# A change to a kernel

A Trainium2 kernel in Tile. Each change is traced through the code before it is run; then its result is given, and at the end why.

## The inputs

From the reference program:

~~~python
D_MODEL = 2048
BATCH = 1
SEQ = 256
DEPTH = 1
DEC_BATCH = 8
DEC_SEQ = 4
PAST_LEN = 2048
PAGE_SIZE = 128
N_MEM = 256
EPS = 1e-6
D_INNER = D_MODEL
SSD_HEAD_DIM = 64
SSD_HEADS = D_INNER // SSD_HEAD_DIM
D_STATE = 128
N_GROUPS = 4
HEADS_PER_GROUP = SSD_HEADS // N_GROUPS
SSD_CONV = 4
CONV_DIM = D_INNER + 2 * N_GROUPS * D_STATE
SSD_CHUNK = 128
GLA_HEADS = 4
GLA_KEY_DIM = D_MODEL // 2
GLA_VAL_DIM = D_MODEL
GLA_HEAD_K = GLA_KEY_DIM // GLA_HEADS
GLA_HEAD_V = GLA_VAL_DIM // GLA_HEADS
GATE_RANK = 16
GATE_TAU = 16.0
GLA_CHUNK = 64
CROSS_HEADS = 4
CROSS_HEAD_DIM = D_MODEL // CROSS_HEADS
FFN_DIM = 5632
FFN_CONV = 3
IN_SIZES = (D_INNER, CONV_DIM, SSD_HEADS, GLA_KEY_DIM, GLA_KEY_DIM, GLA_VAL_DIM, GLA_VAL_DIM, GATE_RANK, D_MODEL, D_MODEL)
IN_DIM = D_INNER + CONV_DIM + SSD_HEADS + 2 * GLA_KEY_DIM + 2 * GLA_VAL_DIM + GATE_RANK + 2 * D_MODEL
kernel_name = "hybrid_ssd_gla_memx_convffn_step"
~~~

The reference program's inputs, by name, type and shape:

~~~text
x_prompt: float32 [1, 256, 2048]
x_sample: float32 [8, 4, 2048]
cache_mem_k: float32 [8, 256, 4, 512]
cache_mem_v: float32 [8, 256, 4, 512]
state_ssd_conv: float32 [8, 3, 3072]
state_ssd: float32 [8, 32, 64, 128]
state_gla: float32 [8, 4, 256, 512]
state_ffn_conv: float32 [8, 2, 11264]
mem_prompt: float32 [1, 256, 2048]
norm_mix: float32 [2048]
w_in: float32 [2048, 15408]
ssd_conv_w: float32 [4, 3072]
ssd_conv_b: float32 [3072]
ssd_dt_bias: float32 [32]
ssd_A_log: float32 [32]
ssd_D: float32 [32]
ssd_norm: float32 [2048]
w_ssd_out: float32 [2048, 2048]
w_gla_gate: float32 [16, 1024]
b_gla_gate: float32 [1024]
gla_norm: float32 [512]
w_gla_out: float32 [2048, 2048]
w_mix_out: float32 [2048, 2048]
norm_cross: float32 [2048]
norm_mem: float32 [2048]
w_cq: float32 [2048, 2048]
w_ck: float32 [2048, 2048]
w_cv: float32 [2048, 2048]
w_co: float32 [2048, 2048]
norm_ffn: float32 [2048]
w_up: float32 [2048, 11264]
ffn_conv_w: float32 [3, 11264]
ffn_conv_b: float32 [11264]
w_down: float32 [5632, 2048]
norm_final: float32 [2048]
~~~

## The kernel

This version passes the check below. Parts that the changes do not touch are left out, as marked.

~~~python
# ... lines 1 to 4 stand in the diff
from concourse._compat import with_exitstack
from concourse.masks import make_identity
F32 = mybir.dt.float32
F32R = mybir.dt.float32r
I32 = mybir.dt.int32
ACT = mybir.ActivationFunctionType
ALU = mybir.AluOpType
AX = mybir.AxisListType
PSUM = bass.MemoryType.PSUM
P = 128
D = 2048
KT = D // P
SEQ = 256
NB = 8
NL = 4
NS = NB * NL
T = SEQ + NS
# ... lines 22 to 34 left out
def hybrid_step(ctx: ExitStack, tc: tile.TileContext, I: dict, O: list):
    nc = tc.nc
    (y_p, y_s, o_pconv, o_pssd, o_pgla, o_pffn, o_pmk, o_pmv, o_sconv, o_sssd, o_sgla, o_sffn) = O
    V, S, G = nc.vector, nc.scalar, nc.gpsimd
    MM, TR = nc.tensor.matmul, nc.tensor.transpose
    def pool(name, bufs=1, **kw):
# ... lines 41 to 46 left out
    def acc_tile():
        return ps.tile([P, 512], F32, tag="acc", bufs=4, name="acc")
    def mm_tile():
        return ps.tile([P, 512], F32, tag="mm", bufs=3, name="mm")
    def la_tile():
        return ps.tile([P, 512], F32, tag="la", bufs=1, name="la")
    ident = const.tile([P, P], F32, name="ident")
    make_identity(nc, ident)
    ones = const.tile([P, P], F32, name="ones")
    V.memset(ones, 1.0)
# ... lines 57 to 60 left out
    V.tensor_tensor(fold4, ident[:, 0:NS], ident[:, NS:2 * NS], ALU.add)
    for q in (2, 3):
        V.tensor_tensor(fold4, fold4, ident[:, q * NS:(q + 1) * NS], ALU.add)
# ... lines 64 to 74 left out
    last_lo = [None]
# ... lines 76 to 79 left out
        last_lo[0] = V.tensor_tensor(lo, raw, hi, ALU.subtract)
# ... lines 81 to 83 left out
    def later(n, fn):
        due.append((loads_done[0] + n, fn))
        due.sort(key=lambda x: x[0])
# ... lines 87 to 103 left out
    def proj_w(load, ncol, X, nk, cons, N=T):
        nt = (ncol + P - 1) // P
        accs = [acc_tile() for _ in range(nt)]
        for k0 in range(0, nk, 4):
            kn = min(4, nk - k0)
            raw = load(k0, kn)
            for s0 in range(0, kn, 2):
                hi, lo = wsplit(raw[:, s0:s0 + 2, :])
                for j in range(nt):
                    m = min(P, ncol - j * P)
                    a = accs[j][0:m, 0:N]
                    cs = slice(j * P, j * P + m)
                    for k in range(2):
                        xh, xl = X(k0 + s0 + k)
                        MM(a, hi[:, k, cs], xh, start=(k0 + s0 + k == 0), stop=False)
                        MM(a, hi[:, k, cs], xl, start=False, stop=False)
                    for k in range(2):
                        xh, xl = X(k0 + s0 + k)
                        MM(a, lo[:, k, cs], xh, start=False, stop=(k0 + s0 + k == nk - 1))
# ... lines 123 to 127 left out
    def proj(w, c0, ncol, X, nk, cons, row0=0):
        def load(k0, kn):
            return wload(w[row0 + k0 * P:row0 + (k0 + kn) * P, c0:c0 + ncol].rearrange("(k p) n -> p k n", p=P))
        return proj_w(load, ncol, X, nk, cons)
    def run(*gens):
        for g in gens:
            for _ in g:
                pass
    def chain(*gens):
        for g in gens:
            yield from g
    def weave(main, bg, n_main, n_bg):
        done = 0
        for i, _ in enumerate(main):
            while done < (i + 1) * n_bg // n_main:
                if next(bg, STOP) is STOP:
                    break
                done += 1
        run(bg)
    def split_from(hi, lo, src, scale):
        S.activation(hi, src, ACT.Identity, scale=scale)
        V.scalar_tensor_tensor(lo, src, scale, hi, ALU.mult, ALU.subtract)
    def split(hi, lo, src):
        S.copy(hi, src)
        V.tensor_tensor(lo, src, hi, ALU.subtract)
    def diag(blk, src):
        f = blk.rearrange("p b t -> p (b t)")
        V.tensor_copy(bass.AP(f.tensor, f.offset, [list(f.ap[0]), [NS + NL, NB], [1, NL]]),
                      src.rearrange("p (b l) -> p b l", l=NL))
# ... lines 157 to 160 left out
    def halves(alloc, name):
        ts = [alloc(f"{name}{i}") for i in range(2)]
        def at(k, n=None):
            t, o = ts[k // 8], k % 8
            if n is None:
                return t[:, o, :], t[:, 8 + o, :]
            return t[:, o:o + n, :], t[:, 8 + o:8 + o + n, :]
# ... lines 168 to 176 stand in the diff
        return a
    def rstd_from(pl, ssq, n, four=False):
        r = pl.tile([P, T], F32, tag="rstd", bufs=1, name="rstd")
        S.activation(r, ssq, ACT.Ln, scale=1.0 / n, bias=epsc[:, 1:2] if four else epsc[:, 0:1])
        S.activation(r, r, ACT.Exp, scale=-0.5)
        return r
# ... lines 183 to 185 left out
    G.affine_select(causal, ones, pattern=[[1, P]], compare_op=ALU.is_ge, fill=0.0, base=0, channel_multiplier=-1)
# ... lines 187 to 189 left out
    bsel = p1.tile([NS, NB, NL], F32, name="bsel")
    G.affine_select(bsel, ones[0:NS, 0:NS], pattern=[[-4, NB], [0, NL]], compare_op=ALU.is_ge, fill=0.0, base=0,
                    channel_multiplier=1)
    G.affine_select(bsel, bsel, pattern=[[4, NB], [0, NL]], compare_op=ALU.is_ge, fill=0.0, base=3, channel_multiplier=-1)
    bmask = p1.tile([P, NB], F32, name="bmask")
# ... lines 195 to 207 left out
    elcol = p1.tile([P, KT, NB], F32, name="elcol")
    scst = p1.tile([P, 24, 24], F32, name="scst")
    rg = p1.tile([P, 4], F32, name="rg")
    cdm = p1.tile([P, NB, NS], F32, name="cdm")
# ... lines 212 to 214 left out
    qdm = p1.tile([P, 2, NB, NS], F32, name="qdm")
    for z in (cdm, att, ats, atsl.bitcast(F32), qdm, lr3.bitcast(F32), gw3.bitcast(F32), dtbd):
        G.memset(z, 0.0)
# ... lines 218 to 225 left out
    X = halves(bigr, "xn")
    with pool("p0") as p0:
# ... lines 228 to 230 left out
        V.tensor_copy(bsel_rep, bsel.rearrange("p b l -> p (b l)").unsqueeze(1).to_broadcast([NS, 4, NS]))
        bsel_rep = bsel_rep.rearrange("p r t -> p (r t)")
        smask = p0.tile([NS, NS], F32, name="smask")
        G.affine_select(smask, causal[0:NS, 0:NS], pattern=[[-4, NB], [0, NL]], compare_op=ALU.is_ge, fill=0.0, base=0,
                        channel_multiplier=1)
        irep = p0.tile([NS, 4, NS], F32, name="irep")
        V.tensor_copy(irep, ident[0:NS, 0:NS].unsqueeze(1).to_broadcast([NS, 4, NS]))
        gm_f = p0.tile([P, P], F32, name="gm_f")
        G.affine_select(gm_f, causal, pattern=[[-64, 2], [0, 64]], compare_op=ALU.is_ge, fill=0.0, base=0,
                        channel_multiplier=1)
        V.tensor_copy(gmask, gm_f)
        vrow = p0.tile([P, P], F32, name="vrow")
        mrow = p0.tile([KT, P], F32, name="mrow")
        mt = p0.tile([P, 2, D], F32, tag="rows", name="mt")
# ... lines 245 to 250 stand in the diff
        def mem_prep(k):
# ... lines 252 to 257 stand in the diff
            n = r.shape[1]
            v = p0.tile([P, 3], F32, tag="rv", bufs=2, name="rv")[:, 0:n]
            q = p0.tile([P, 3], F32, tag="rq", bufs=2, name="rq")[:, 0:n]
            V.tensor_scalar(v, r, 1.0 / D, EPS, ALU.mult, ALU.add)
            last_root[0] = S.activation(r, v, ACT.Sqrt)
            V.reciprocal(r, r)
# ... lines 264 to 267 left out
        mrs = p0.tile([P, 2], F32, name="mrs")
        def mem_proj(w, hd, dst, prep=None):
            def feed():
                for k0 in range(0, KT, 2):
                    src = w[k0 * P:(k0 + 2) * P, 512 * hd:512 * hd + 512].rearrange("(k p) n -> p k n", p=P)
                    if prep is not None and k0 == 0:
# ... lines 274 to 280 stand in the diff
                        mem_load(nc.sync, 256 * k0, 256 * k0 + 512)
                        if k0 == 4:
                            mem_load(nc.sync, 1536, 2048)
                    for k in range(2):
                        if prep is not None:
                            prep(k0 + k)
# ... lines 287 to 297 stand in the diff
                    MM(accs[m], mn_hi[:, kk, ms_], hi[:, 0, :], start=(kk == 0), stop=False)
                    MM(accs[m], mn_lo[:, kk, ms_], hi[:, 0, :], start=False, stop=False)
                for m in range(2):
                    ms_ = slice(m * P, (m + 1) * P)
                    MM(accs[m], mn_hi[:, kk, ms_], lo[:, 0, :], start=False, stop=(kk == KT - 1))
                yield
            if prep is not None:
                V.tensor_reduce(mrs, mss, AX.X, ALU.add)
                root(mrs)
            t = p0.tile([P, 2, 512], F32, tag="mp", bufs=2, name="mp")
            for m in range(2):
# ... lines 309 to 318 stand in the diff
                i, q = kk // 2 % 2, kk // 4
                S.activation(sq, mt[:, i, q * 512:(q + 1) * 512], ACT.Square, accum_out=mss[:, i, q:q + 1])
        with tc.manual_schedule(engines={mybir.EngineType.PE, mybir.EngineType.Activation, mybir.EngineType.DVE,
                                        mybir.EngineType.SP}):
            wm = mm_tile()
            for _ in range(8):
                MM(wm[:, 0:P], ones, ones, start=True, stop=True)
            run(mem_proj(I["w_ck"], 0, o_pmk, prep_mem))
        xp = p0.tile([P, 2, D], F32, tag="rows", name="xp")
        xs = p0.tile([P, D], F32, name="xs")
        G.memset(xs, 0.0)
        xts = [xp[:, 0, :], xp[:, 1, :], xs]
        G.dma_start(out=dtb, in_=I["ssd_dt_bias"].unsqueeze(1))
        G.dma_start(out=alog, in_=I["ssd_A_log"].unsqueeze(1))
        r = 0
        for nm, n in names:
            G.dma_start(out=vrow[r:r + n, :], in_=I[nm].rearrange("(t p) -> t p", p=P))
            vofs[nm] = (r, n)
            r += n
        crow = p0.tile([96, P], F32, name="crow")
        G.dma_start(out=crow, in_=I["ssd_conv_w"].rearrange("k (t p) -> (k t) p", p=P))
        drow = p0.tile([P, 2 * KT], F32, name="drow")
        G.dma_start(out=drow, in_=I["ssd_D"].unsqueeze(0).to_broadcast([P, 2 * KT]))
        srow = p0.tile([96, 6, P], F32, name="srow")
        for q in range(6):
# ... lines 344 to 359 stand in the diff
            a = mm_tile()
            TR(a[:, 0:r], vrow[0:r, :], ident[0:r, 0:r])
            TR(a[:, 128:224], crow, ident[0:96, 0:96])
            yield
            V.tensor_copy(vcol[:, 0:r], a[:, 0:r])
            V.tensor_scalar(scw, a[:, 128:224], 0.5, None, ALU.mult)
# ... lines 366 to 373 left out
            for i in range(3):
                V.tensor_scalar(dg[:, i, :], ident, ss[:, i:i + 1], None, ALU.mult)
            yield
            a = mm_tile()
            MM(a[:, 0:T], ones, dg.rearrange("p c t -> p (c t)")[:, 0:T], start=True, stop=True)
            V.tensor_copy(rtok, a[:, 0:T])
        rtok = p0.tile([P, T], F32, name="rtok")
        def x_prep():
            gx = vec("norm_mix")
            for k in range(KT):
                a = mm_tile()
                for i, xt in enumerate(xts):
                    TR(a[:, i * P:(i + 1) * P], xt[:, k * P:(k + 1) * P], ident)
                if k % 2 == 0:
                    xf = p0.tile([P, 2, T], F32, tag="xf", bufs=3, name="xf")
                S.copy(xf[:, k % 2, :], a[:, 0:T])
# ... lines 390 to 393 left out
                split_from(*X(k), xr, gx[:, k:k + 1])
                yield
            for q in range(2):
                a = mm_tile()
                for i in range(3):
                    TR(a[:, i * 96:(i + 1) * 96], srow[:, 3 * q + i, :], ident[0:96, 0:96])
# ... lines 400 to 402 left out
            MM(a[:, 0:NB], bsel_rep, ident[0:NS, 0:NS].rearrange("p (b l) -> p b l", l=NL)[:, :, 0], start=True, stop=True)
            V.tensor_copy(bmask, a[:, 0:NB])
# ... lines 405 to 408 left out
        weave(mem_proj(I["w_cv"], 0, o_pmv), x_norm(), KT, 18)
        weave(chain(mem_proj(I["w_ck"], 1, o_pmk), mem_proj(I["w_cv"], 1, o_pmv)), x_prep(), 2 * KT - 2, 19)
# ... lines 411 to 496 left out
    pa = pa_cm.__enter__()
    def a4(name):
        return pa.tile([P, 4, T], F32, tag="a4", bufs=4, name=name)
    def b2(name):
        return pa.tile([P, 512], F32, tag="b2", bufs=10, name=name)
    def r2(name):
        return pa.tile([P, 512], F32R, tag="r2", bufs=3, name=name)
    def c4(shape, name):
        return pa.tile(shape, F32, tag="c4", bufs=6, name=name)
    def e2(name):
        return pa.tile([P, 2, T], F32, tag="e2", bufs=7, name=name)
    def th_tile():
        return pa.tile([P, T], F32, tag="th", bufs=2, name="th")
# ... lines 510 to 524 left out
        S.activation(out, a, ACT.Identity, scale=scw[:, 72 + ct:73 + ct], bias=vcol[:, cb_o + ct:cb_o + ct + 1])
# ... lines 526 to 543 left out
        S.activation(th, a, ACT.Tanh, scale=0.5)
# ... lines 545 to 550 left out
    def stack_r(dst, src):
        S.copy(dst, src)
        for q in (1, 3):
            rows = slice(q * NS, (q + 1) * NS)
# ... lines 555 to 559 left out
    def ssd_proj(g, out):
        xsT = a4("xsT")
        cache = pa.tile([P, 1, 27, 4], F32, tag="cache", bufs=2, name="cache")
        for j2 in range(2):
# ... lines 564 to 567 left out
        late.append(lambda cache=cache: conv_cache(cache, 512 * g))
        if g % 2 == 0:
            bcp = [e2("bc") for _ in range(2)]
            cache = pa.tile([P, 2, 27, 2], F32, tag="cache", bufs=2, name="cache")
# ... lines 572 to 579 left out
        for j2 in range(2):
# ... lines 581 to 588 left out
    def ssd_scan(g, xsT, sz):
# ... lines 590 to 658 left out
        for u in range(3):
            if u < 2:
                m = c4([P, 4, SEQ], "m")
                ea = b2("ea").rearrange("p (r n) -> p r n", n=P)
                for w in range(2):
                    ab, rr = abs_[2 * u + w], slice(2 * w, 2 * w + 2)
                    for r in range(2):
                        h = h0 + 4 * u + 2 * w + r
                        for c in range(2):
                            S.activation(m[:, 2 * w + r, c * P:(c + 1) * P], ab[:, r, c * P:(c + 1) * P], ACT.Relu,
                                         scale=-1.0, bias=tokc[:, c, 32 + h:33 + h])
# ... lines 670 to 678 left out
            if prev is not None:
                uu, pm, pea = prev
                a = mm_tile()
                for w in range(2):
                    o = w * SEQ
                    for s in range(3):
                        for e in range(2):
                            q = 2 * w + e
                            hs = slice((4 * uu + q) * 64, (4 * uu + q + 1) * 64)
                            rows = slice(64 * e, 64 * e + 64)
# ... lines 689 to 707 left out
        S.activation(mss, mss, ACT.Exp, scale=-1.0)
# ... lines 709 to 732 left out
        for q in range(NB // 2):
            sin = sins[q]
            if q % 2 == 0:
                bblk = r2("bblk").rearrange("p (b n) -> p b n", n=P)
                V.tensor_tensor(bblk, bst.unsqueeze(1).to_broadcast([P, 4, P]),
                                bmask[:, 2 * q:2 * q + 4].unsqueeze(2).to_broadcast([P, 4, P]), ALU.mult)
            for e in range(2):
                a = mm_tile()
                for t in range(4):
                    TR(a[:, t * P:(t + 1) * P], sin[:, e, t * P:(t + 1) * P], ident)
                st = b2("st")
                S.copy(st, a)
                sts.append(st)
# ... lines 746 to 762 left out
            for e in range(2):
                later(2, lambda q=q, e=e: nc.sync.dma_start(
                    out=o_sssd[2 * q + e, h0:h0 + 8].rearrange("(t e) x n -> (e x) t n", e=2),
                    in_=sins[q][:, e, :].rearrange("p (t n) -> p t n", n=P)))
        ys = b2("ys")
        V.tensor_tensor(heads(ys), heads(ysi[0]), hb(eas[:, h0:h0 + 8], P), ALU.mult)
        for r in range(2):
            q, c = slice(NS * r, NS * r + NS), slice(256 * r, 256 * r + 256)
            V.tensor_tensor(ys[q, c], ys[q, c], ysa[0][q, c], ALU.add)
        us = b2("us").rearrange("p (t l) -> p t l", l=P)[:, :, 0:NS]
        V.tensor_tensor(us, xsT[:, :, SEQ:T], dcol[:, 4 * g:4 * g + 4].unsqueeze(2).to_broadcast([P, 4, NS]), ALU.mult)
# ... lines 774 to 780 left out
        acc = pa.tile([P, T], F32, tag="sq", bufs=1, name="sqa")
        for t in range(4):
            if t == 0:
                S.activation(acc, sz[:, t, :], ACT.Square)
            else:
                s = th_tile()
                S.activation(s, sz[:, t, :], ACT.Square)
                V.tensor_tensor(acc, acc, s, ALU.add)
        yield
# ... lines 790 to 796 stand in the diff
        if n % 2 == 0:
            pairs.append(big.tile([P, KT, T], F32R, tag="bigf", bufs=1, name="un"))
        un = pairs[-1][:, 8 * (n % 2):8 * (n % 2) + 8, :]
        for t in range(4):
            V.tensor_tensor(u[:, t, :], u[:, t, :], rstd, ALU.mult)
# ... lines 802 to 804 left out
        fin.append(un)
    def mo_tile(name):
        return pa.tile([P, 2, T], F32, tag="mo", bufs=4, name=name)
    def out_proj(n, take, j2s=range(KT // 2)):
        w = I["w_ssd_out"] if n < 2 else I["w_gla_out"]
        for j2 in j2s:
            yield from proj(w, 256 * j2, 256, paired(pairs[n]), 8, take(j2), row0=1024 * (n % 2))
    def to_dram(dst, j2, fn):
        m = []
        def cons(j, a):
            if j == 0:
                m.append(mo_tile("mo"))
# ... lines 817 to 820 left out
    def gate(o, dst, j2s):
        for j2 in j2s:
            yield from proj(I["w_in"], o + 256 * j2, 256, X, KT,
                            to_dram(dst, j2, lambda m, a: S.activation(m, a, ACT.Tanh, scale=0.5)))
    def first_half(n, dst):
        return out_proj(n, lambda j2: to_dram(dst, j2, lambda m, a: S.copy(m, a)))
    def gated_a():
        got = []
        def load(j2):
# ... lines 830 to 832 left out
            got.append(ts)
        for j2 in range(2):
            later(1 + j2, lambda j2=j2: load(j2))
        def take(j2):
            def cons(j, a):
                m, g = got[j2]
                V.tensor_tensor(m[:, j, :], a, m[:, j, :], ALU.add)
                V.scalar_tensor_tensor(m[:, j, :], g[:, j, :], 1.0, m[:, j, :], ALU.add, ALU.mult)
                if j == 1:
                    later(2, lambda: nc.sync.dma_start(out=mg_d[:, 2 * j2:2 * j2 + 2, :], in_=m))
                    if j2 + 2 < KT // 2:
                        later(3, lambda: load(j2 + 2))
            return cons
        return out_proj(1, take)
    def gla_proj(h, out):
        vT, sr = a4("vT"), a4("sr")
        for j2 in range(2):
            def consv(j, a, j2=j2):
                S.copy(vT[:, 2 * j2 + j, :], a)
            yield from proj(I["w_in"], O_V + 512 * h + 256 * j2, 256, X, KT, consv)
        for j2 in range(2):
            def consr(j, a, j2=j2):
                silu2(a, sr[:, j2 * 2 + j, :])
            yield from proj(I["w_in"], O_R + 512 * h + 256 * j2, 256, X, KT, consr)
        eb, qe, ke, kd = e2("eb"), e2("qe"), e2("ke"), e2("kd")
        kde = pa.tile([P, 2, 2, 64], F32, tag="kde", bufs=1, name="kde")
# ... lines 859 to 903 left out
        for _ in proj(I["w_in"], O_K + 256 * h, 256, X, KT, consk):
# ... lines 905 to 908 left out
    def gla_scan(h, eb, qe, ke, kd, kde, vT, sr):
        sq = pa.tile([P, T], F32, tag="sq", bufs=1, name="sqa")
# ... lines 911 to 1003 left out
        MM(osa, atsl, vst, start=True, stop=False)
# ... lines 1005 to 1035 left out
    def start(n):
        kind, i = units[n]
        got = []
# ... lines 1039 to 1041 left out
        for _ in range(n):
# ... lines 1043 to 1048 left out
    for n in range(8):
# ... lines 1050 to 1052 left out
        if n in (2, 4, 6):
            half = first_half(0, ma_d) if n == 2 else gated_a() if n == 4 else first_half(2, mb_d)
            parts = [steps(nxt, 12), half, nxt]
# ... lines 1056 to 1059 left out
        weave(chain(*parts), scan, N_MAIN[n], N_BG[n])
# ... lines 1061 to 1063 left out
    pb = ctx.enter_context(pool("pb"))
    def bigr2(name):
        return pb.tile([P, KT, T], F32R, tag="bigr2", bufs=2, name=name)
    mx = halves(bigr2, "mx")
# ... lines 1068 to 1070 left out
    def load_b(j2):
        ts = [pc.tile([P, 2, T], F32, tag="mbg", bufs=9, name=x) for x in ("mb", "mg", "gb")]
        for t, d in zip(ts, (mb_d, mg_d, gb_d)):
            if j2 < 7 or d is not gb_d:
                G.dma_start(out=t, in_=d[:, 2 * j2:2 * j2 + 2, :])
        gated.append(ts)
    order = [7] + list(range(7))
    for j2 in order[:3]:
        load_b(j2)
    g7 = gated[0][2]
    run(proj(I["w_in"], O_GB + 256 * 7, 256, X, KT,
             lambda j, a: S.activation(g7[:, j, :], a, ACT.Tanh, scale=0.5)))
    def gated_b(j2):
        n = order.index(j2)
        def cons(j, a):
# ... lines 1086 to 1089 left out
            split_from(*mx(2 * j2 + j), m, 0.5)
# ... lines 1091 to 1094 left out
    def load_x(j2):
        m = pc.tile([P, 2, T], F32, tag="hx", bufs=3, name="hx")
        G.dma_start(out=m, in_=x_d[:, 2 * j2:2 * j2 + 2, :])
        hx.append(m)
    for j2 in range(3):
        load_x(j2)
    run(out_proj(3, gated_b, order))
    def sq_add(acc, ht, t):
        if t == 0:
            S.activation(acc, ht, ACT.Square)
        else:
            sq = pb.tile([P, T], F32, tag="sq", bufs=2, name="sq")
            S.activation(sq, ht, ACT.Square)
            V.tensor_tensor(acc, acc, sq, ALU.add)
    def added(ht, t, a, gcol, out, acc):
        V.tensor_tensor(ht, a, ht, ALU.add)
# ... lines 1111 to 1117 stand in the diff
    acc = pb.tile([P, T], F32, tag="sqa", bufs=1, name="sqa")
    for j2 in range(KT // 2):
        def cons(j, a, j2=j2):
            added(hx[j2][:, j, :], 2 * j2 + j, a, vec("norm_cross"), hn, acc)
        run(proj(I["w_mix_out"], 256 * j2, 256, mx, KT, cons))
# ... lines 1123 to 1129 stand in the diff
    px = px_cm.__enter__()
    def x4(name):
        return px.tile([P, 2, 512], F32, tag="x4", bufs=5, name=name)
    def k4(name):
        return px.tile([P, 4, 256], F32, tag="k4", bufs=4, name=name)
    def r4(name):
        return px.tile([P, 4, 256], F32R, tag="r4", bufs=2, name=name)
    def q2(name):
        return px.tile([P, 2, 256], F32R, tag="q2", bufs=6, name=name)
    def v2(name):
        return r4(name).rearrange("p d m -> p (d m)").rearrange("p (m d) -> p m d", m=2)
    SC = 512 ** -0.5
    qsm = px.tile([P, 4, NS], F32, name="qsm")
    xq = px.tile([P, 16, 4, 48], F32, name="xq")
    pms = px.tile([P, 2, 4, 48], F32, name="pms")
    for z in (xq, pms):
        G.memset(z, 0.0)
    tmp = k4("tmp")
    same = tmp[:, 0, 0:NS].rearrange("p (g l) -> p g l", l=4)
    V.tensor_reduce(same, ident.rearrange("p (g i l) -> p g l i", i=4, l=4), axis=AX.X, op=ALU.add)
    fold = px.tile([P, NB, 4], F32, name="fold")
# ... lines 1151 to 1153 left out
    total = px.tile([P, NB, 4, 4], F32, name="total")
    V.tensor_copy(total, same.unsqueeze(2).to_broadcast([P, NB, 4, 4]))
    part = tmp[:, 1, 0:NS].rearrange("p (g i) -> p g i", i=4)
    V.tensor_reduce(part, ident.rearrange("p (g i l) -> p g i l", i=4, l=4), axis=AX.X, op=ALU.add)
    imask = px.tile([P, 4], F32, name="imask")
    V.tensor_reduce(imask, part.rearrange("p g i -> p i g"), axis=AX.X, op=ALU.add)
    def softmax(src, n, out):
        mx = px.tile([P, 1], F32, tag="mx", bufs=3, name="mx")
        V.tensor_reduce(mx[0:n], src, axis=AX.X, op=ALU.max)
        V.tensor_scalar(mx[0:n], mx[0:n], -SC, None, ALU.mult)
        sm = px.tile([P, 1], F32, tag="sm", bufs=3, name="sm")
        S.activation(out, src, ACT.Exp, scale=SC, bias=mx[0:n], accum_out=sm[0:n])
        V.reciprocal(sm[0:n], sm[0:n])
        V.tensor_scalar(out, out, sm[0:n], None, ALU.mult)
    def softmax_end(pr):
        rs = px.tile([P, 1], F32, tag="sm", bufs=3, name="rs")
        V.reciprocal(rs, pr[2][:, 1:2])
        pe = pr[3][:, 1, :].rearrange("p (i m) -> p i m", i=4)
        V.scalar_tensor_tensor(pe, pr[0].unsqueeze(1).to_broadcast([P, 4, 64]), rs,
                               imask.unsqueeze(2).to_broadcast([P, 4, 64]), ALU.mult, ALU.mult)
        return pe.rearrange("p i m -> p (i m)")
    def transpose_half(kv, d2):
        a = mm_tile()
        for d in range(2):
            for m in range(2):
                dd = 2 * d2 + d
                TR(a[:, d * 256 + m * P:d * 256 + (m + 1) * P], kv[:, m, dd * P:(dd + 1) * P], ident)
        return a.rearrange("p (d m) -> p d m", m=256)
    qps = []
    rc = []
    def q_proj(hd):
        qp = []
        qps.append(qp)
        for j2 in range(2):
            def cons(j, a, j2=j2):
# ... lines 1189 to 1220 stand in the diff
                MM(a[32 * i:32 * i + 32, e * P:(e + 1) * P], ident[:, 32 * e:32 * e + 32], qsm.rearrange("p d t -> p (d t)"),
                   start=True, stop=True)
        for i in range(4):
            r = slice(32 * i, 32 * i + 32)
# ... lines 1225 to 1306 stand in the diff
                TR(a[:, m * SEQ + l * P:m * SEQ + (l + 1) * P], prs[l][:, m * P:(m + 1) * P], ident)
        pTh = px.tile([P, 2, SEQ], F32R, tag="pTh", bufs=1, name="pTh")
# ... lines 1309 to 1330 stand in the diff
        yield
        a = mm_tile()
        for d in range(4):
            MM(a[:, d * NS:(d + 1) * NS], os_[:, d * P:(d + 1) * P], fold, start=True, stop=True)
        split(*(x[:, :, SEQ:T] for x in co(4 * hd, 4)),
              a[:, 0:4 * NS].rearrange("p (d l) -> p d l", l=NS))
        yield
    res = {}
    def out_cons(j2):
# ... lines 1340 to 1361 stand in the diff
    gfin = pf.tile([P, KT], F32, name="gfin")
    fst = pf.tile([P, FT // 4, 8, 16], F32, name="fst")
    hf = halves(bigr, "hf")
    h = bigf("h")
    for j2 in range(KT // 2):
        G.dma_start(out=h[:, 2 * j2:2 * j2 + 2, :], in_=h_d[:, 2 * j2:2 * j2 + 2, :])
    acc = pb.tile([P, T], F32, tag="sqa", bufs=1, name="sqa")
    res.update(h=h, hf=hf, acc=acc)
    frow = pf.tile([P, 5 + FT // 4, P], F32, name="frow")
    G.memset(frow[:, 0:5], 0.0)
    for i in range(5):
        src = I["ffn_conv_w"][i] if i < 3 else I["ffn_conv_b"] if i == 3 else I["norm_final"]
        G.dma_start(out=frow[0:88 if i < 4 else KT, i, :], in_=src.rearrange("(t p) -> t p", p=P))
    crows = I["state_ffn_conv"].rearrange("b k c -> (b k) c").rearrange("r (i q t p) -> i t r q p", i=2, t=4, p=P)
    for i in range(2):
        for t in range(4):
            r0 = 64 * i + 16 * t
            G.dma_start(out=frow[r0:r0 + 16, 5:], in_=crows[i, t])
    def ffn_cols():
        fs = fst.rearrange("p q t c -> p q (t c)")
        for i0 in range(0, 5 + FT // 4, 4):
            a = mm_tile()
            for i in range(i0, i0 + 4):
                TR(a[:, (i - i0) * P:(i - i0 + 1) * P], frow[:, i, :], ident)
            av = a.rearrange("p (a t) -> p a t", t=P)
            if i0 == 0:
                V.tensor_copy(fcol, av[:, :, 0:88])
            elif i0 == 4:
                V.tensor_copy(gfin, av[:, 0, 0:KT])
                V.tensor_copy(fs[:, 0:3], av[:, 1:4])
            else:
                V.tensor_copy(fs[:, i0 - 5:i0 - 1], av)
# ... lines 1394 to 1400 stand in the diff
    def ffn_conv(ct, a, out, st, cache):
        u = pf.tile([P, SEQ], F32, tag="fu", bufs=3, name="fu")
        sp = pf.tile([P, NB, 6], F32, tag="fsp", bufs=4, name="fsp")
        G.tensor_copy(sp[:, :, 0:2], st.rearrange("p (b k) -> p b k", k=2))
        V.tensor_tensor(u, a[:, 0:SEQ], rf[0][:, 0:SEQ], ALU.mult)
# ... lines 1406 to 1408 left out
        S.activation(out[:, 0:SEQ], u, ACT.Identity, scale=w2, bias=wb)
        S.copy(cache[:, 0:2], u[:, SEQ - 2:SEQ])
        S.copy(cache[:, 2:18].rearrange("p (b k) -> p b k", k=2), sp[:, :, 4:6])
# ... lines 1412 to 1417 left out
    def ffn_caches(todo):
        a = mm_tile()
        for i, (ch0, cache) in enumerate(todo):
            TR(a[0:72, i * P:(i + 1) * P], cache.rearrange("p c t -> p (c t)"), ident)
        n = len(todo)
        st = pf.tile([72, 4, P], F32, tag="fcs", bufs=2, name="fcs")
        S.copy(st[:, 0:n].rearrange("r n p -> r (n p)"), a[0:72, 0:n * P])
        for i, (ch0, cache) in enumerate(todo):
# ... lines 1426 to 1429 left out
    def ffn_up(b0, n):
        pr = bigr2("pr")
        todo = []
        for q0 in range(b0, b0 + n, 4):
# ... lines 1434 to 1436 left out
            for j2 in range(2):
                av = [pf.tile([P, T], F32, tag="av", bufs=4, name="av") for _ in range(2)]
# ... lines 1439 to 1441 left out
                def consg(j, a, j2=j2, av=av, st=st):
# ... lines 1443 to 1447 left out
                    kk = q0 - b0 + t
                    split(pr[:, kk, :], pr[:, BLK + kk, :], gv)
                c0 = (q0 + 2 * j2) * P
                run(proj(I["w_up"], c0, 256, hf, KT, consa))
                run(proj(I["w_up"], FF + c0, 256, hf, KT, consg))
            todo += [(q0 * P, ca), (FF + q0 * P, cg)]
        store.append(todo)
        return pr
    warm = pf.tile([P, 1], F32, name="warm")
    facc = pf.tile([P, T], F32, name="facc")
    def ffn_down(b0, n, pr, last):
        def X2(k):
            return pr[:, k, :], pr[:, BLK + k, :]
        while store:
            late.append(lambda todo=store.pop(0): ffn_caches(todo))
        for j2 in range(KT // 2):
# ... lines 1464 to 1482 left out
    rows = [(0, slice(0, P)), (P, slice(0, P)), (T - P, slice(P - NS, P))]
# ... lines 1484 to 1492 left out
    for i, (b0, n) in enumerate(blocks):
        pr = ffn_up(b0, n)
# ... lines 1495 to 1502 left out
    for i, (t0, _) in enumerate(rows):
        MM(b[:, i:i + 1], facc[:, t0:t0 + P], ones[:, 0:1], start=True, stop=True)
    V.tensor_copy(fr, b[:, 0:3])
    for i, (t0, _) in enumerate(rows):
# ... lines 1507 to 1509 left out
    S.activation(fr, fr, ACT.Sqrt, scale=1.0 / D, bias=epsc[:, 0:1])
    V.reciprocal(fr, fr)
    def scaled(eng, i, c0, c1):
        r = rows[i][1]
        src = yrow[i][r, c0:c1] if c1 <= 1536 else ybank[i][r, 0:512]
# ... lines 1515 to 1541 left out
def kernel(**inputs):
# ... lines 1543 to 1548 left out
    arrays, ins = {}, {}
    for name in _INS:
        a = _np.ascontiguousarray(inputs[name])
        arrays[f"in_{name}_dram"] = a
        ins[name] = nc.dram_tensor(f"in_{name}_dram", a.shape, _mybir.dt.from_np(a.dtype), kind="ExternalInput").ap()
# ... lines 1554 to 1559 left out
~~~

## The check

Each version is built for the chip and then run in the instruction-level simulator with its race detector on. The run must end, and the outputs must be finite and agree with the reference within bounds. A version can fail by a data race, a semaphore race, a deadlock, NaN or inf, wrong values, a read of memory that it has not written, or a refusal by the build. The simulator fills memory that was never written with NaN and refuses most reads of bytes that still belong to an earlier tile. Tile gives a tile its slot at its first write; tiles of one tag take their slots in the order in which the code first writes them, while other ready work may be reordered; a deadlock over slots is found when the kernel is built.

## Change 1, to the kernel above

~~~diff
--- before.py
+++ after.py
@@ -1,4 +1,4 @@
-from contextlib import ExitStack
+from contextlib import ExitStack, nullcontext
 import concourse.bass as bass
 import concourse.tile as tile
 from concourse import mybir
@@ -168,9 +168,11 @@
         return at
     def paired(u):
         return lambda k: (u[:, k % 4 + k // 4 * 8, :], u[:, 4 + k % 4 + k // 4 * 8, :])
-    def summed(tile, sq):
+    def parts_of(tile, sq):
         hl = [tile(x) for x in ("sqh", "sql")]
         split(*hl, sq)
+        return hl
+    def summed(hl):
         a = mm_tile()
         for i in range(2):
             MM(a[:, 0:T], ones.bitcast(F32R), hl[i], start=(i == 0), stop=(i == 1))
@@ -245,6 +247,7 @@
         def mem_load(eng, c0, c1):
             eng.dma_start(out=mt[:, :, c0:c1], in_=I["mem_prompt"][0, :, c0:c1].rearrange("(i p) c -> p i c", p=P))
         mem_load(S, 0, 256)
+        mem_load(S, 256, 512)
         S.dma_start(out=mrow, in_=I["norm_mem"].rearrange("(t p) -> t p", p=P))
         S.activation(epsc[:, 2:3], epsc[:, 0:1], ACT.Sqrt)
         gmem = p0.tile([P, KT], F32, name="gmem")
@@ -252,6 +255,10 @@
             a = acc_tile() if k % 2 else mm_tile()
             for i in range(2):
                 TR(a[:, i * P:(i + 1) * P], mt[:, i, k * P:(k + 1) * P], ident)
+            if k == 0:
+                g = mm_tile()
+                TR(g[:, 0:KT], mrow, ident[0:KT, 0:KT])
+                V.tensor_copy(gmem, g[:, 0:KT])
             split_from(mn_hi[:, k, :], mn_lo[:, k, :], a[:, 0:SEQ], gmem[:, k:k + 1])
         last_root = [None]
         def root(r):
@@ -274,7 +281,6 @@
                         raw = wp.tile([P, 2, 512], F32, tag="raw", bufs=RB, name="raw")
                         nc.sync.dma_start(out=raw[:, 0:1, :], in_=src[:, 0:1, :])
                         nc.sync.dma_start(out=raw[:, 1:2, :], in_=src[:, 1:2, :])
-                        mem_load(nc.sync, 256, 512)
                     else:
                         raw = wload(src)
                     if prep is not None and k0 in (2, 4):
@@ -287,11 +293,12 @@
                         yield wsplit(raw[:, k:k + 1, :])
             accs = [acc_tile() for _ in range(2)]
             ws = feed()
-            ready = [next(ws) for _ in range(3)] if prep is not None else []
+            ready = [next(ws) for _ in range(2)] if prep is not None else []
             for kk in range(KT):
-                w_ = next(ws, None)
-                if w_ is not None:
-                    ready.append(w_)
+                for _ in range(1 if prep is None or kk != 1 else 2):
+                    w_ = next(ws, None) if kk or prep is None else None
+                    if w_ is not None:
+                        ready.append(w_)
                 hi, lo = ready.pop(0)
                 for m in range(2):
                     ms_ = slice(m * P, (m + 1) * P)
@@ -309,10 +316,6 @@
                 S.activation(t[:, m, :], accs[m], ACT.Identity, scale=mrs[:, m:m + 1])
             G.dma_start(out=dst[0, :, hd, :].rearrange("(m p) d -> p m d", p=P), in_=t)
         def prep_mem(kk):
-            if kk == 0:
-                a = mm_tile()
-                TR(a[:, 0:KT], mrow, ident[0:KT, 0:KT])
-                V.tensor_copy(gmem, a[:, 0:KT])
             mem_prep(kk)
             if kk % 2:
                 sq = p0.tile([P, 512], F32, name="junk")
@@ -344,16 +347,17 @@
             G.dma_start(out=srow[:, q, :], in_=I["state_ssd_conv"].rearrange("b k c -> (b k) c")[
                 :, q * 512:(q + 1) * 512].rearrange("r (t p) -> t r p", p=P))
         G.dma_start(out=xs[0:NS], in_=I["x_sample"].rearrange("b l d -> (b l) d"))
-        for i in range(2):
-            G.dma_start(out=xp[:, i, :], in_=I["x_prompt"][0, i * P:(i + 1) * P, :])
+        for q in range(4):
+            cs = slice(q * 512, (q + 1) * 512)
+            later(2 + q, lambda cs=cs: nc.sync.dma_start(
+                out=xp[:, :, cs], in_=I["x_prompt"][0, :, cs].rearrange("(i p) c -> p i c", p=P)))
         def x_norm():
             sp4 = p0.tile([P, 3, 4], F32, name="sp4")
             ss = p0.tile([P, 3], F32, name="ss")
-            for i in (2, 0, 1):
-                for q in range(4):
-                    junk = p0.tile([P, 512], F32, name="junk")
-                    S.activation(junk, xts[i][:, q * 512:(q + 1) * 512], ACT.Square, accum_out=sp4[:, i, q:q + 1])
-                    yield
+            for i, q in [(2, q) for q in range(4)] + [(i, q) for q in range(4) for i in range(2)]:
+                junk = p0.tile([P, 512], F32, name="junk")
+                S.activation(junk, xts[i][:, q * 512:(q + 1) * 512], ACT.Square, accum_out=sp4[:, i, q:q + 1])
+                yield
             V.tensor_reduce(ss, sp4, AX.X, ALU.add)
             root(ss)
             yield
@@ -790,7 +794,9 @@
         yield from finish(sz, acc, vec("ssd_norm")[:, 4 * g:4 * g + 4], True)
     fin, pairs = [], []
     def finish(u, sq, gcol, four):
-        ssq = summed(lambda x: pa.tile([P, 512], F32R, tag="b2", bufs=10, name=x)[:, 0:T], sq)
+        hl = parts_of(lambda x: pa.tile([P, 512], F32R, tag="b2", bufs=10, name=x)[:, 0:T], sq)
+        yield
+        ssq = summed(hl)
         rstd = rstd_from(pa, ssq[:, 0:T], 512, four)
         yield
         n = len(fin)
@@ -1111,7 +1117,7 @@
         split_from(*out(t), ht, gcol[:, t:t + 1])
         sq_add(acc, ht, t)
     def rstd_of():
-        ssq = summed(lambda x: pb.tile([P, T], F32R, tag="sq", bufs=2, name=x), rst.pop())
+        ssq = summed(rst.pop())
         return rstd_from(pb, ssq[:, 0:T], D)
     rst = []
     hn = halves(bigr, "hn")
@@ -1123,7 +1129,7 @@
         G.dma_start(out=h_d[:, 2 * j2:2 * j2 + 2, :], in_=hx[j2])
         if j2 + 3 < KT // 2:
             load_x(j2 + 3)
-    rst.append(acc)
+    rst.append(parts_of(lambda x: pb.tile([P, T], F32R, tag="sq", bufs=2, name=x), acc))
     pc_cm.__exit__(None, None, None)
     co = halves(bigr2, "co")
     px_cm = pool("px")
@@ -1189,32 +1195,74 @@
                 if j == 0:
                     qp.append((q2("qh"), q2("ql")))
                 d = 2 * j2 + j
-                qs = px.tile([P, T], F32, tag="qs", bufs=2, name="qs")
-                V.tensor_tensor(qs, a, rc[0], ALU.mult)
-                split(qp[j2][0][:, j, :], qp[j2][1][:, j, :], qs[:, 0:SEQ])
-                S.copy(qsm[:, d, :], qs[:, SEQ:T])
+                qs = px.tile([P, SEQ], F32, tag="qs", bufs=2, name="qs")
+                V.tensor_tensor(qs, a[:, 0:SEQ], rc[0][:, 0:SEQ], ALU.mult)
+                V.tensor_tensor(qsm[:, d, :], a[:, SEQ:T], rc[0][:, SEQ:T], ALU.mult)
+                split(qp[j2][0][:, j, :], qp[j2][1][:, j, :], qs)
             yield from proj(I["w_cq"], 512 * hd + 256 * j2, 256, hn, KT, cons)
-    def mem_rows(src, name, eng=G):
-        t = x4(name)
-        eng.dma_start(out=t, in_=src.rearrange("(p m) d -> p m d" if name == "kc" else "(m p) d -> p m d", p=P))
+    last = [None]
+    def cache(out, src):
+        with tc.issue_after(last[0].ins) if last[0] is not None else nullcontext():
+            last[0] = G.dma_start(out=out, in_=src)
+    def rows_of(src, spread=False):
+        t = x4("kc" if spread else "vc")
+        cache(t, src.rearrange("(p m) d -> p m d" if spread else "(m p) d -> p m d", p=P))
         return t
-    def turn(kc, b):
+    def turn(kc):
         t = k4("kT").rearrange("p d m -> p (d m)")
-        V.transpose(t, kc.rearrange("p s d -> p (s d)"))
+        with tc.issue_after(last_lo[0].ins):
+            V.transpose(t, kc.rearrange("p s d -> p (s d)"))
         return t.rearrange("p (s x c) -> p x s c", s=2, c=32)
+    def keys(hd, b):
+        return rows_of(I["cache_mem_k"][b, :, hd, :], True)
+    ahead = {}
+    def prompt_keys(hd):
+        ahead[hd] = rows_of(o_pmk[0, :, hd, :])
     def attend(hd):
-        loads = [(I["cache_mem_k"][b, :, hd, :], "kc") for b in range(NB)]
-        loads.insert(4, (o_pmk[0, :, hd, :], "kp"))
-        if hd == 0:
-            loads = loads[4:]
-        loads.append((o_pmv[0, :, hd, :], "vp"))
-        loads += [(I["cache_mem_v"][b, :, hd, :], "vc") for b in range(4, NB)]
-        got = []
         vq = big.tile([P, 4, 2, 512], F32, tag="bigf", bufs=1, name="vq")
-        def rows():
-            while loads and len(got) < 4:
-                got.append(mem_rows(*loads.pop(0)))
-            return got.pop(0)
+        ssc = la_tile()
+        kc, kT, vc = [], [], []
+        def vals(b):
+            src = I["cache_mem_v"][b, :, hd, :]
+            if b < 4:
+                cache(vq[:, b], src.rearrange("(m p) d -> p m d", p=P))
+            else:
+                vc.append(rows_of(src))
+        def scores(q, half):
+            for x in range(8 * half, 8 * half + 8):
+                for j in (3, 2, 1, 0):
+                    MM(ssc[NS * j:NS * j + NS, 0:64], xq[:, x, j, 16 * q:16 * q + 32], kT[4 * q + j][:, 4 * (x % 4) + x // 4],
+                       start=(q == 0 and x == 0), stop=(q == 1 and x == 15))
+        def prompt_scores(l):
+            a = mm_tile()
+            ls = slice(l * P, (l + 1) * P)
+            for d in range(4):
+                qh, ql = (x[:, d % 2, ls] for x in qps[hd][d // 2])
+                MM(a[:, 0:256], qh, kh[:, d, :], start=(d == 0), stop=False)
+                MM(a[:, 0:256], qh, kl[:, d, :], start=False, stop=False)
+                MM(a[:, 0:256], ql, kh[:, d, :], start=False, stop=(d == 3))
+            return a
+        def prompt_softmax(a):
+            pp = px.tile([P, 256], F32, tag="prp", bufs=2, name="prp")
+            softmax(a[:, 0:256], P, pp)
+            return pp
+        def prompt_out(d):
+            a = mm_tile()
+            ds_ = slice(d * P, (d + 1) * P)
+            for m in range(2):
+                MM(a[:, 0:SEQ], vh[:, m, ds_], pTh[:, m, :], start=(m == 0), stop=False)
+                MM(a[:, 0:SEQ], vh[:, m, ds_], pTl[:, m, :], start=False, stop=False)
+                MM(a[:, 0:SEQ], vl[:, m, ds_], pTh[:, m, :], start=False, stop=(m == 1))
+            split(*(x[:, 0:SEQ] for x in co(4 * hd + d)), a[:, 0:SEQ])
+        kp = ahead.pop(hd)
+        for b in range(4):
+            kc.append(keys(hd, b))
+        vp = rows_of(o_pmv[0, :, hd, :])
+        kh, kl = r4("kTh"), r4("kTl")
+        for d2 in range(2):
+            a = transpose_half(kp, d2)
+            split(kh[:, 2 * d2:2 * d2 + 2, :], kl[:, 2 * d2:2 * d2 + 2, :], a)
+            yield
         a = mm_tile()
         for e in range(4):
             for i in (3, 2, 1, 0):
@@ -1225,82 +1273,21 @@
             for q in range(2):
                 S.copy(xq[r, :, :, 32 * q + 4 * i:32 * q + 4 * i + 4],
                        a[r].rearrange("p (x q j l) -> p q x j l", q=2, j=4, l=NL)[:, q])
-        ssc = la_tile()
-        kT = list(turned) if hd == 0 else []
-        def load_v(b):
-            G.dma_start(out=vq[:, b], in_=I["cache_mem_v"][b, :, hd, :].rearrange("(m p) d -> p m d", p=P))
-        def scores(q, half):
-            for x in range(8 * half, 8 * half + 8):
-                for j in (3, 2, 1, 0):
-                    MM(ssc[NS * j:NS * j + NS, 0:64], xq[:, x, j, 16 * q:16 * q + 32], kT[4 * q + j][:, 4 * (x % 4) + x // 4],
-                       start=(q == 0 and x == 0), stop=(q == 1 and x == 15))
-        for b in range(4):
-            if hd:
-                kT.append(turn(rows(), b))
-            load_v(b)
-            yield
-        kp = rows()
-        kh, kl = r4("kTh"), r4("kTl")
-        for d2 in range(2):
-            a = transpose_half(kp, d2)
-            split(kh[:, 2 * d2:2 * d2 + 2, :], kl[:, 2 * d2:2 * d2 + 2, :], a)
-            yield
-        for q in range(2):
-            for half in range(2):
-                scores(q, half)
-                yield
-            if q == 0:
-                for b in range(4, NB):
-                    kT.append(turn(rows(), b))
-                    yield
-        mxl = px.tile([P, 1], F32, tag="mx", bufs=3, name="mxl")
-        V.tensor_reduce(mxl, ssc[:, 0:64], axis=AX.X, op=ALU.max)
+        yield
         prs = []
         for l in range(2):
-            a = mm_tile()
-            ls = slice(l * P, (l + 1) * P)
-            for d in range(4):
-                qh, ql = (x[:, d % 2, ls] for x in qps[hd][d // 2])
-                MM(a[:, 0:256], qh, kh[:, d, :], start=(d == 0), stop=False)
-                MM(a[:, 0:256], qh, kl[:, d, :], start=False, stop=False)
-                MM(a[:, 0:256], ql, kh[:, d, :], start=False, stop=(d == 3))
-            if l == 0:
-                am = mm_tile()
-                TR(am[0:1, 0:P], mxl, ident)
-                mw = k4("mw")
-                mr = mw[0:1, 1, 0:32].rearrange("o (g l) -> o g l", l=4)
-                mw = mw[0:1, 0, 0:P].rearrange("o (g i l) -> o g i l", i=4, l=4)
-                V.tensor_reduce(mr, am[0:1, 0:P].rearrange("o (g i l) -> o g l i", i=4, l=4), axis=AX.X, op=ALU.max)
-                V.tensor_copy(mw, mr.unsqueeze(2).to_broadcast([1, NB, 4, 4]))
-            else:
-                pr = softmax_end(pr)
-            pp = px.tile([P, 256], F32, tag="prp", bufs=2, name="prp")
-            softmax(a[:, 0:256], P, pp)
-            prs.append(pp)
-            yield
-            if l == 0:
-                an = mm_tile()
-                MM(an[:, 0:1], mw.rearrange("o g i l -> o (g i l)"), ones[0:1, 0:1], start=True, stop=True)
-                mb = px.tile([P, 1], F32, tag="mx", bufs=3, name="mb")
-                V.tensor_scalar(mb, an[:, 0:1], -SC, None, ALU.mult)
-                pk = k4("pu")
-                pu = pk[:, 0, 0:64]
-                su = px.tile([P, 1], F32, tag="sm", bufs=3, name="su")
-                S.activation(pu.rearrange("p (c s) -> p s c", s=2), ssc[:, 0:64].rearrange("p (s c) -> p s c", s=2), ACT.Exp, scale=SC, bias=mb, accum_out=su)
-                yield
-                MM(an[:, 1:2], total.rearrange("p g i l -> p (g i l)"), su, start=True, stop=True)
-                pr = (pu, su, an, pk)
-                yield
-        vp = rows()
-        vh, vl = v2("vph"), v2("vpl")
-        split(vh, vl, vp)
-        a = mm_tile()
-        for m in range(2):
-            TR(a[:, m * P:(m + 1) * P], pr[:, m * P:(m + 1) * P], ident)
-        for q in range(2):
-            V.tensor_copy(pms.rearrange("p m j x -> p (m j) x")[:, :, 32 * q:32 * q + 16],
-                          a[:, 0:2 * P].rearrange("p (y q x) -> p q y x", q=2, x=16)[:, q])
-        yield
+            a = prompt_scores(l)
+            if l:
+                kT.append(turn(kc[1]))
+            yield
+            prs.append(prompt_softmax(a))
+            kT.append(turn(kc[2 * l]))
+            yield
+        kT.append(turn(kc[3]))
+        for b in range(4, NB):
+            kc.append(keys(hd, b))
+            if b % 2:
+                vals(b // 2 - 2)
         a = mm_tile()
         for m in range(2):
             for l in range(2):
@@ -1309,22 +1296,69 @@
         pTl = px.tile([P, 2, SEQ], F32R, tag="pTl", bufs=1, name="pTl")
         split(pTh.rearrange("p m l -> p (m l)"), pTl.rearrange("p m l -> p (m l)"), a)
         yield
+        for half in range(2):
+            scores(0, half)
+            yield
+        for b in range(4, NB):
+            kT.append(turn(kc[b]))
+            if b == 7:
+                vh, vl = v2("vph"), v2("vpl")
+                split(vh, vl, vp)
+            yield
+        for b in range(4, NB):
+            vals(b)
+            if b % 2:
+                vals(b // 2)
+        if hd < 3:
+            prompt_keys(hd + 1)
+        for half in range(2):
+            scores(1, half)
+            yield
+        mxl = px.tile([P, 1], F32, tag="mx", bufs=3, name="mxl")
+        V.tensor_reduce(mxl, ssc[:, 0:64], axis=AX.X, op=ALU.max)
+        prompt_out(0)
+        yield
+        am = mm_tile()
+        TR(am[0:1, 0:P], mxl, ident)
+        mw = k4("mw")
+        mr = mw[0:1, 1, 0:32].rearrange("o (g l) -> o g l", l=4)
+        mw = mw[0:1, 0, 0:P].rearrange("o (g i l) -> o g i l", i=4, l=4)
+        V.tensor_reduce(mr, am[0:1, 0:P].rearrange("o (g i l) -> o g l i", i=4, l=4), axis=AX.X, op=ALU.max)
+        V.tensor_copy(mw, mr.unsqueeze(2).to_broadcast([1, NB, 4, 4]))
+        yield
+        an = mm_tile()
+        MM(an[:, 0:1], mw.rearrange("o g i l -> o (g i l)"), ones[0:1, 0:1], start=True, stop=True)
+        mb = px.tile([P, 1], F32, tag="mx", bufs=3, name="mb")
+        V.tensor_scalar(mb, an[:, 0:1], -SC, None, ALU.mult)
+        pk = k4("pu")
+        pu = pk[:, 0, 0:64]
+        su = px.tile([P, 1], F32, tag="sm", bufs=3, name="su")
+        S.activation(pu.rearrange("p (c s) -> p s c", s=2), ssc[:, 0:64].rearrange("p (s c) -> p s c", s=2), ACT.Exp,
+                     scale=SC, bias=mb, accum_out=su)
+        yield
+        prompt_out(1)
+        yield
+        MM(an[:, 1:2], total.rearrange("p g i l -> p (g i l)"), su, start=True, stop=True)
+        pr = softmax_end((pu, su, an, pk))
+        yield
+        prompt_out(2)
+        yield
+        a = mm_tile()
+        for m in range(2):
+            TR(a[:, m * P:(m + 1) * P], pr[:, m * P:(m + 1) * P], ident)
+        for q in range(2):
+            V.tensor_copy(pms.rearrange("p m j x -> p (m j) x")[:, :, 32 * q:32 * q + 16],
+                          a[:, 0:2 * P].rearrange("p (y q x) -> p q y x", q=2, x=16)[:, q])
+        yield
+        prompt_out(3)
+        yield
         osa = la_tile()
-        vcs = [vq[:, b] for b in range(4)] + [rows() for _ in range(4)]
+        vcs = [vq[:, b] for b in range(4)] + vc
         for q in (1, 0):
             for m in range(2):
                 for j in (3, 2, 1, 0):
                     MM(osa[NS * j:NS * j + NS, :], pms[:, m, j, 16 * q:16 * q + 32], vcs[4 * q + j][:, m, :],
                        start=(q == 1 and m == 0), stop=(q == 0 and m == 1))
-        yield
-        for d in range(4):
-            a = mm_tile()
-            ds_ = slice(d * P, (d + 1) * P)
-            for m in range(2):
-                MM(a[:, 0:SEQ], vh[:, m, ds_], pTh[:, m, :], start=(m == 0), stop=False)
-                MM(a[:, 0:SEQ], vh[:, m, ds_], pTl[:, m, :], start=False, stop=False)
-                MM(a[:, 0:SEQ], vl[:, m, ds_], pTh[:, m, :], start=False, stop=(m == 1))
-            split(*(x[:, 0:SEQ] for x in co(4 * hd + d)), a[:, 0:SEQ])
             yield
         os_ = k4("os").rearrange("p d m -> p (d m)")[:, 0:512]
         S.copy(os_, osa)
@@ -1340,22 +1374,11 @@
         return lambda j, a: added(res["h"][:, 2 * j2 + j, :], 2 * j2 + j, a, vec("norm_ffn"), res["hf"], res["acc"])
     wo = [proj(I["w_co"], 256 * j2, 256, co, KT, out_cons(j2)) for j2 in range(KT // 2)]
     late.append(lambda: rc.append(rstd_of()))
-    first = []
-    for b in range(4):
-        later(5 + b, lambda b=b: first.append(mem_rows(I["cache_mem_k"][b, :, 0, :], "kc", nc.sync)))
-    turned = []
-    def ahead():
-        for i in range(10):
-            yield
-        for b in range(4):
-            yield
-            with tc.issue_after(last_lo[0].ins):
-                turned.append(turn(first[b], b))
-            yield
-    weave(q_proj(0), ahead(), 16, 18)
+    prompt_keys(0)
+    run(q_proj(0))
     for hd in range(4):
         main = q_proj(hd + 1) if hd < 3 else chain(steps(wo[0], 6), steps(wo[1], 6))
-        weave(main, attend(hd), 16 if hd < 3 else 12, 28)
+        weave(main, attend(hd), 16 if hd < 3 else 12, 27)
     px_cm.__exit__(None, None, None)
     pf = ctx.enter_context(pool("pf"))
     fcol = pf.tile([P, 4, 88], F32, name="fcol")
@@ -1394,7 +1417,7 @@
     run(*wo[:5])
     late.append(ffn_cols)
     run(*wo[5:])
-    rst.append(acc)
+    rst.append(parts_of(lambda x: pb.tile([P, T], F32R, tag="sq", bufs=2, name=x), acc))
     rf = []
     late.append(lambda: rf.append(rstd_of()))
     store = []
~~~

### Trace

1. Hunks in order.
 - `nullcontext` import.
 - `summed` becomes `parts_of` (split) plus `summed(hl)` (matmuls).
 - Memory preparation: `mem_load(S, 256, 512)` moves to the ACT queue, the `gmem` transpose moves into `mem_prep(0)`, and `ready` starts at 2.
 - `x_prompt` loads become four column blocks under `later(2 + q, ...)`, and `x_norm` walks them by column.
 - `finish` gains a yield between split and sum (tag `b2`).
 - `rst` now carries split parts (tag `sq`, bufs 2).
 - `q_proj`: `qs` shrinks to [128,256], and `qsm` is written by VectorE directly.
 - `attend` is reordered, with `cache` chaining the Pool DMAs (tags `x4` 5, `k4` 4, `r4` 2, `mm` 3, `la` 1, `bigf` 1).
 - Head 0 loses its special preload. The tail uses `parts_of`.

2. Does every column of `mt` have a writer before its first read? ACT issues 0:256 and 256:512. At k0=2 SP issues 512:1024; at k0=4 it issues 1024:1536 and 1536:2048. `prep(3)` reads 384:512, `prep(4)` reads 512:640, and the Square at kk=13 reads 1536:2048 after the k0=4 load. All are emitted earlier, so Tile orders each read behind its DMA.

3. Is `gmem` written before `split_from`? In `mem_prep(0)` the transpose into `g` and `V.tensor_copy(gmem, g[:, 0:KT])` precede the split. `mm` then holds `wm`, `a` and `g`: three slots, and `wm` has no reader left to wait for. Closed.

4. Does the new lookahead run dry or too deep, given that program order is kept on four engines? Prime: weights 0 and 1. At kk=0 nothing is fetched and weight 0 is popped. At kk=1 two are fetched, giving [1,2,3], and 1 is popped. At kk=8 weight 9 is fetched, giving [8,9,10]-like depth three after correction below. At kk=15 the iterator returns None and the last weight is popped.

5. Correction of step 4: after kk=1, `ready` is [2,3]. kk=2 fetches 4; kk=8 fetches 10 and holds [8,9,10]; kk=13 fetches 15. Three are held at most, against four before. Without `prep` there is still one fetch per kk. No starvation.

6. Is `xp` written before `x_norm` reads it? In `weave(..., KT, 18)` a non-prep `mem_proj` performs load n at kk=2(n-1). Block q is queued for load 2+q: kk=2, 4, 6, 8. After four `xs` steps, block 0 is first read at background step 5 (i=4), block 1 at step 7 (i=6), block 2 at step 9 (i=7, since 8·18//16=9), block 3 at step 11 (i=9). Each block is issued at least one main step earlier, provided `due` fires when the count reaches its number. The body of `wload` is left out; the printed `loads_done[0] + n` reads that way. The first SP write waits for `mt`, the earlier `rows` tile, whose readers are all emitted by then.

7. Can `finish` holding two `b2` slots across a yield block other users? `summed` is emitted one background step later, with about one main step between, and `b2` has ten slots. The extra step is finished inside the same weave, so `pairs` is complete for the next unit.

8. Do the `sq` parts collide? `sq_add` is done before `parts_of` takes both slots, and `rstd_of` frees them in `late` before any `wo` consumer calls `sq_add`. The second set follows `run(*wo[5:])`. `S.copy` and `V.tensor_tensor` into F32R tiles are the same operations as before.

9. `x4`, five slots, in first-write order for head 0: kp, kc0–kc3, vp, kc4–kc7, vc4–vc7, next kp.
 - vp takes kp's slot, whose last reads are the two `transpose_half` calls.
 - kc4–kc7 follow kc0–kc3, whose `turn` calls all precede.
 - vc4, vc5, vc6, vc7 and the next kp follow vp, read by `split(vh, vl, vp)` at b=7, and kc4–kc7, all turned.
 - Next head's kc0–kc3 follow vc4–vc7, read by the `osa` matmuls emitted earlier.
Does the Pool chain invert this? `cache` adds each edge to the previous DMA in this very order, with `vals(0..3)` to `vq` between. `vq` waits for the previous head's `osa` reads, also earlier. No cycle.

10. `k4`, four slots: kT0 to kT3 are turned as kc[0], kc[1], kc[2], kc[3], since at l=1 `turn(kc[1])` comes before `turn(kc[2*l])`. kT4 needs a slot of kT0 to kT3, freed by `scores(0, 0..1)`, emitted before. `mw`, `pu` and `os` take slots of kT4 to kT7 after `scores(1, ...)`. `turn` is ordered after the latest `lo` write, which is older work. No loop.

11. `vals` indices: b=5 and 7 give 0 and 1 in the first loop, then 2 and 3. All four `vq` rows are written before `vcs`. vc holds 4 to 7 in order.

12. `r4`: kTh and kTl end with `prompt_scores(1)`, then vh and vl are written at b=7 and last read by `prompt_out(3)`, before the next head. `vh` and `pTh` exist before `prompt_out(0)`. `q2` has six slots: head 1's second pair needs head 0's first pair, read by background calls four and six, well before main step 16.

13. Is `qsm` overwritten by the next head before it is read? The fold matmuls run in the third background call (i=1), while the next head's consumer comes around main step 8. VectorE reads one PSUM operand, `a`, and SBUF `rc[0]`, which is legal by the Trainium skill's PSUM page.

14. `la`: `ssc` is written at `scores(0)`, read by the max and the Exp, then `osa` follows. `an` holds one of three `mm` slots across `prompt_out(1)` and is freed in `softmax_end`. Its second `start=True` clears bits only, as the PSUM page states for `first_mm`, and column 0 was already read into `mb`.

15. Head 3: `steps(wo[0], 6)` reads co for k 0 to 11, heads 0 to 2, all finished. The local names `cache` in other functions are parameters or own locals, so the new function does not shadow them.

16. The riskiest new access is the `x_norm` read of `xp`; the `later(2 + q, ...)` counts close it by at least one main step. The slot orders of `x4` and `k4` are acyclic and the values are unchanged. The forecast is that the version passes, with the unseen firing rule of `due` as the main remainder of doubt.

Verdict before the run: it passes the check (chance of passing: 82 in 100).

### Result

The version passed the check.

## Why change 1 passed

A near version read memory that it had not written, or went out of bounds:

~~~text
RuntimeError: Attempt to read data for sbuf tensor xp_467 (id: 102) accessed memory that's potentially conflicting with
  - mt_153 (line 246, id: 47)
~~~

From that version to this one:

~~~diff
--- before.py
+++ after.py
@@ -350,5 +350,5 @@
         for q in range(4):
             cs = slice(q * 512, (q + 1) * 512)
-            later(3 + q, lambda cs=cs: nc.sync.dma_start(
+            later(2 + q, lambda cs=cs: nc.sync.dma_start(
                 out=xp[:, :, cs], in_=I["x_prompt"][0, :, cs].rearrange("(i p) c -> p i c", p=P)))
         def x_norm():
~~~

The tightest place is `x_norm`, which runs in `weave(mem_proj(I["w_cv"], 0, o_pmv), x_norm(), KT, 18)` and reads `xp` one column block at a time. `xp` and `mt` share tag `rows`, so columns not yet loaded still hold `mt`.

In this `mem_proj`, load n is made at kk = 2(n-1). With `later(2 + q, ...)` the four block loads are issued at kk = 2, 4, 6 and 8. By `(i + 1) * n_bg // n_main` the blocks are first read after main steps 4, 6, 7 and 9. Each load is therefore emitted before its read, by one step for the last two blocks, and Tile can order the read behind it.

With `later(3 + q, ...)` the loads fall at kk = 4, 6, 8 and 10. Blocks 0 and 1 still precede their reads, because `main` advances first. Block 2 would be loaded at kk = 8 but is read after step 7, and block 3 at kk = 10 but read after step 9. The message names exactly this pair of tiles: `xp_467` read over `mt_153`. It does not name the columns; block 2 is likely the first. The rule comes from the code's emission order together with the message. The body that fires `due` is left out, but the two runs agree with firing at the counted load.

On a chip. No chip run of this version is shown, and a pass in the simulator leaves that open.

The trace in hindsight. The forecast was right. Step 6 decided it: its loads at kk 2, 4, 6, 8 and reads at i = 4, 6, 7, 9 recount correctly, and so does the margin of one main step.

Step 4 is false in "At kk=8 weight 9 is fetched": it is weight 10, as step 5 itself says.

Step 6 rested on the left-out `wload` body for the firing rule, and said so; the pass together with the near failure settles that doubt. Steps 7 and 8 rested on left-out pacing and on when `late` runs, and step 15 on the left-out yields of `proj_w`; the result shows no failure there in the simulator.

To carry over. When a load is deferred by a count of main-loop loads and its reader is paced by a weave, tabulate for every block the main step that emits the write and the one that emits the first read; the later blocks can be too late where the first is not.
